# A change to a kernel

A Trainium2 kernel in Tile. Each change is traced through the code before it is run; then its result is given, and at the end why.

## The inputs

From the reference program:

~~~python
D_MODEL = 1024
BATCH = 1
SEQ = 1024
DEPTH = 2
CHUNK = 64
Q_BLOCK = 128
ATTN_WIDTH = D_MODEL // 2
RWKV_WIDTH = D_MODEL - ATTN_WIDTH
ATTN_HEADS = 4
ATTN_HEAD_DIM = ATTN_WIDTH // (2 * ATTN_HEADS)
ROT_DIM = ATTN_HEAD_DIM // 4
ROPE_THETA = 500000.0
SUBLN_EPS = 1e-5
RWKV_HEAD_SIZE = 64
RWKV_HEADS = RWKV_WIDTH // RWKV_HEAD_SIZE
W_LORA = max(32, int(round(1.8 * RWKV_WIDTH ** 0.5 / 32)) * 32)
A_LORA = max(32, int(round(1.8 * RWKV_WIDTH ** 0.5 / 32)) * 32)
G_LORA = max(32, int(round(0.6 * RWKV_WIDTH ** 0.8 / 32)) * 32)
GN_EPS = 64e-5
RWKV_IN = 3 * RWKV_WIDTH + W_LORA + A_LORA + G_LORA
IN_W = 3 * ATTN_WIDTH + RWKV_IN
N_EXPERT_GROUPS = 4
EXPERTS_PER_GROUP = 8
N_EXPERTS = N_EXPERT_GROUPS * EXPERTS_PER_GROUP
TOP_K = 2
D_EXPERT = D_MODEL // 4
ROW_BLOCK = 128
NORM_EPS = 1e-6
kernel_name = "hymba_diffattn_rwkv7_hmoe_adaln"
~~~

The reference program's inputs, by name, type and shape:

~~~text
x: float32 [1, 1024, 1024]
c: float32 [1, 1024]
positions: int32 [1, 1024]
ada_w: float32 [2, 1024, 6144]
ada_b: float32 [2, 6144]
norm1_g: float32 [2, 1024]
norm2_g: float32 [2, 1024]
w_in: float32 [2, 1024, 3232]
w_out: float32 [2, 1024, 1024]
attn_lambda: float32 [2, 4, 64]
attn_subln_g: float32 [2, 128]
rwkv_shift_mu: float32 [2, 1696]
rwkv_w0: float32 [2, 512]
rwkv_w_up: float32 [2, 32, 512]
rwkv_a0: float32 [2, 512]
rwkv_a_up: float32 [2, 32, 512]
rwkv_g_up: float32 [2, 96, 512]
rwkv_k_k: float32 [2, 512]
rwkv_k_a: float32 [2, 512]
rwkv_r_k: float32 [2, 8, 64]
rwkv_lnx_g: float32 [2, 512]
rwkv_lnx_b: float32 [2, 512]
moe_w_group: float32 [2, 1024, 4]
moe_b_group: float32 [2, 4]
moe_w_router: float32 [2, 1024, 32]
moe_b_router: float32 [2, 32]
moe_w_gate: float32 [2, 32, 1024, 256]
moe_w_up: float32 [2, 32, 1024, 256]
moe_w_down: float32 [2, 32, 256, 1024]
final_g: float32 [1024]
~~~

## The kernel

This version passes the check below. Parts that the changes do not touch are left out, as marked.

~~~python
import itertools
import math
from contextlib import ExitStack
import numpy as np
import concourse.bass as bass
import concourse.tile as tile
from concourse import mybir
from concourse._compat import with_exitstack
F32 = mybir.dt.float32
F32R = mybir.dt.float32r
BF16 = mybir.dt.bfloat16
I32 = mybir.dt.int32
AF = mybir.ActivationFunctionType
OP = mybir.AluOpType
AX = mybir.AxisListType
PSUM = bass.MemoryType.PSUM
DRAM = bass.MemoryType.DRAM
T = 1024
D = 1024
NT = 8
NK = 8
L = 2
IN_W = 3232
RW0 = 1536
# ... lines 25 to 31 left out
INV_FREQ = [float(np.float32(500000.0) ** np.float32(-i / 16.0)) for i in range(0, 16, 2)]
class Trunk:
# ... lines 34 to 40 stand in the diff
        return self.tc.tile_pool(**kw)
    def rsqrt(self, pool, x, n, eps, scale, name):
# ... lines 43 to 49 left out
        for _ in range(3):
# ... lines 51 to 54 left out
    def dump(self, name, src):
        if name in self.dbg:
            self.nc.sync.dma_start(self.dbg[name], src)
# ... lines 58 to 131 left out
    def conditioning(self, work, psum):
# ... lines 133 to 135 left out
        pt = psum.tile([128, 8], F32, name="c_ps", tag="aa")
        nc.tensor.transpose(pt, crow, self.ident[0:8, 0:8])
        cc = work.tile([128, 8], F32, name="c_cm")
        nc.vector.tensor_copy(cc, pt)
        th = work.tile([128, 8], F32, name="c_th")
        nc.scalar.activation(th, cc, AF.Tanh, scale=0.5)
        nc.vector.tensor_scalar(th, th, 0.5, 0.5, op0=OP.mult, op1=OP.add)
        nc.vector.tensor_mul(cc, cc, th)
        self.crep = self.cst.tile([128, 8, 32], F32, name="crep")
        nc.vector.tensor_copy(self.crep, cc[:, :, None].to_broadcast([128, 8, 32]))
        for l in range(L):
            self.mrow[l] = self.dram.tile([12, 4, 128], F32, name=f"mrow{l}")
            self.mv[l] = self.cst.tile([128, 16], F32, name=f"mv{l}")
# ... lines 149 to 170 stand in the diff
                pt = psum.tile([128, 128], F32, name="ada_t", tag="aa")
                nc.tensor.transpose(pt, mE, self.ident)
                nc.vector.tensor_copy(self.mv[l][:, 4 * b:4 * b + 4], pt[:, 0:128:32])
            else:
                nc.scalar.dma_start(self.mrow[l][b], mE.rearrange("(j r) n -> j r n", r=32)[:, 0, :])
            yield
    def mod_row(self, l, j):
        return self.mrow[l].rearrange("b j n -> (b j n)")[1024 * j:1024 * j + 1024]
    def params(self, l, work, psum):
# ... lines 180 to 182 left out
        def put(r0, n, src):
            q.dma_start(rows[r0:r0 + n], src.rearrange("(t p) -> t p", p=128))
# ... lines 185 to 196 left out
        ps = psum.tile([128, 42], F32, name="prow_ps", tag="aa")
# ... lines 198 to 215 left out
    def norm1(self, l, tile_of, work, psum):
# ... lines 217 to 221 left out
        for g in range(2):
# ... lines 223 to 239 left out
            for k in range(NK):
                pt = psum.tile([128, 4, 128], F32, name="n1_t", tag="aa")
                for i in range(4):
                    nc.tensor.transpose(pt[:, i, :], xs[i][:, k * 128:(k + 1) * 128], self.ident)
                tmp = work.tile([128, 512], F32, name="n1_tmp", tag="n1_tmp", bufs=2)
                nc.scalar.activation(tmp, pt.rearrange("p a b -> p (a b)"), AF.Identity,
                                     bias=self.mv[l][:, k:k + 1], scale=g1[:, k:k + 1])
                hi, lo = self.hh[k][:, 512 * g:512 * g + 512], self.hl[k][:, 512 * g:512 * g + 512]
                (nc.scalar.copy if k % 2 else nc.vector.tensor_copy)(hi, tmp)
                nc.vector.tensor_tensor(lo, tmp, hi.bitcast(F32), op=OP.subtract)
    def store_h(self):
        for g in range(2):
            for k in range(NK):
                for j, x in enumerate((self.hh[k], self.hl[k])):
                    self.nc.scalar.dma_start(self.hd[4 * g:4 * g + 4, :, j, k, :].rearrange("t p n -> p t n"),
                                           x[:, 512 * g:512 * g + 512].bitcast(F32).rearrange("p (t n) -> p t n", n=128))
    def split_w(self, wp, srcs, n, tag, k0=0, nk=NK, bufs=None, raw=None):
        nc = self.nc
        if raw is None:
            raw = wp.tile([128, nk, n], F32, name=f"{tag}_raw", tag=f"{tag}_raw", bufs=2)
        for off, src in srcs:
            m = src.shape[1]
            nc.sync.dma_start(raw[:, :, off:off + m], src[128 * k0:128 * (k0 + nk)].rearrange("(k p) n -> p k n", p=128))
        hi = wp.tile([128, nk, n], F32R, name=f"{tag}_hi", tag=f"{tag}_hi", bufs=bufs)
        lo = wp.tile([128, nk, n], F32R, name=f"{tag}_lo", tag=f"{tag}_lo", bufs=bufs)
# ... lines 265 to 271 stand in the diff
        for s in range(2):
            sl = slice(512 * s, 512 * s + 512)
            for k in range(NK):
# ... lines 275 to 280 stand in the diff
        nc.scalar.activation(dst, ps[0:rows], AF.Identity, bias=0.0, scale=self.omu[0:rows, m:m + 1])
        nc.vector.scalar_tensor_tensor(dst[:, 1:T], ps[0:rows, 0:T - 1], self.mu[0:rows, m:m + 1], dst[:, 1:T],
                                       op0=OP.mult, op1=OP.add)
    def first_weights(self, l, stack, side):
        w_in = self.a["w_in"][l]
        wp = stack.enter_context(self.pool(name=f"wA{l}", bufs=2, side=side))
        wl1 = self.split_w(wp, [(0, w_in[:, 3136:3232]), (96, w_in[:, 3072:3104])], 128, "wa")
        wl2 = wp.tile([128, NK, 32], F32, name="wa2", bufs=1)
        self.nc.sync.dma_start(wl2, w_in[:, 3104:3136].rearrange("(k p) n -> p k n", p=128))
        wk = self.split_w(wp, [(0, w_in[:, RW0 + 512:RW0 + 640])], 128, "wa")
        self.wA = wp, wl1, wl2, wk
    def rwkv_a(self, l, psum, side, beside):
        nc, a = self.nc, self.a
        w_in = a["w_in"][l]
        with ExitStack() as s:
            rp = s.enter_context(self.pool(name="rA", bufs=1, side=side))
            ep = s.enter_context(self.pool(name="eA", bufs=1, side=side))
            if self.wA is None:
                self.first_weights(l, s, side)
            wp, wl1, wl2, wk = self.wA
# ... lines 301 to 310 stand in the diff
            nc.scalar.activation(self.sg[0:96], l1[0:96], AF.Tanh, scale=0.5)
            nc.vector.tensor_scalar(self.sg[0:96], self.sg[0:96], 0.5, 0.5, op0=OP.mult, op1=OP.add)
            nc.scalar.activation(l1[96:128], l1[96:128], AF.Tanh)
            p2 = psum.tile([128, T], F32, name="pj2", tag="pj")
            for s_ in range(2):
                sl = slice(512 * s_, 512 * s_ + 512)
                for i in range(2):
                    for j, h in enumerate((self.hh, self.hl)):
                        for q in range(4):
                            nc.tensor.matmul(p2[32 * q:32 * q + 32, sl], wl2[:, 2 * q + i, :], h[2 * q + i][:, sl].bitcast(F32),
                                             start=(i == 0 and j == 0), stop=(i == 1 and j == 1), tile_position=(0, 32 * q))
# ... lines 322 to 327 left out
                nc.scalar.dma_start(a_up[32 * q:32 * q + 32], a["rwkv_a_up"][l])
            self.store_h()
# ... lines 330 to 336 stand in the diff
            self.spill = []
            self.bsum = self.lay.tile([128, 4, 8, 2], F32, name="bsum", tag="bsum")
            for hp in range(4):
                krv(hp)
                sp = {n: self.dram.tile(sh, F32, name=f"sp_{n}{hp}", tag=f"sp_{n}{hp}_{l}") for n, sh in (
                    ("z", [128, 3, 2, 8, 128]), ("av", [128, 2, 8, 128]), ("dr", [128, 2, 16, 64]))}
# ... lines 343 to 348 stand in the diff
                if hp == 2:
                    next(sv, None)
    def rwkv_half(self, l, hp, half, rp, ep, psum, krv, l1, l2, w_up, a_up, sp):
        nc = self.nc
        H = 512
        tk = slice(H * half, H * half + H)
        c8 = slice(8 * half, 8 * half + 8)
        def tl(name, shape=None, pool=rp):
            return pool.tile(shape or [128, H], F32, name=name, tag=name)
# ... lines 358 to 360 left out
        avt, z = tl("avt", [128, 2, 4, 128]), tl("z", [128, 3, 2, 4, 128])
        arv, bkb, rk = tl("arv", [128, 4, 8, 64]), tl("bkb", [128, 2, 8, 64]), tl("rk")
        bk, P, u, kk, ta, th = tl("bk", [128, 2, 8, 64]), tl("P"), tl("u"), tl("kk"), tl("ta"), tl("th")
        sq = tl("sq", pool=ep)
        nc.scalar.activation(sq, k, AF.Square, scale=self.k_k[:, hp:hp + 1])
        nb = psum.tile([128, H], F32, name="nb", tag="m2")
        nc.tensor.matmul(nb, self.bd.rearrange("p a b -> p (a b)"), sq, start=True, stop=True)
        nv, nrm = tl("nv", pool=ep), tl("nrm", pool=ep)
# ... lines 369 to 377 left out
        nc.scalar.activation(th, zw, AF.Tanh, bias=self.hw0[:, hp:hp + 1], scale=0.5)
        nc.scalar.activation(ta, za, AF.Tanh, bias=self.ha0[:, hp:hp + 1], scale=0.5)
        nc.vector.tensor_scalar(th, th, 1.0, None, op0=OP.add)
# ... lines 381 to 413 left out
        for src, dst in ((bkb, z[:, 0]), (arv[:, 2:4], avt)):
            for j in range(2):
                x = src[:, j].rearrange("p c t -> p (c t)")
                ps = psum.tile([128, 4, 128], F32, name="tp", tag="aa")
# ... lines 418 to 436 left out
        for hp, blk, ps, rs in blocks():
# ... lines 438 to 442 left out
        tmp = work.tile([128, 32, 32], F32, name="sv_m", tag=tags[2], bufs=1)
# ... lines 444 to 450 left out
        for hp, blk, ps, rs in blocks():
# ... lines 452 to 460 left out
        for hp in range(4):
# ... lines 462 to 479 left out
    def rwkv_front(self, t, pool, psum):
# ... lines 481 to 483 left out
        lo = [slice(64 * p, 64 * p + 32) for p in range(2)]
        up = [slice(64 * p + 32, 64 * p + 64) for p in range(2)]
# ... lines 486 to 491 left out
        ps = psum.tile([128, 8, 32], F32, name="rb_q", tag="rb")
# ... lines 493 to 498 left out
        ps = psum.tile([128, 8, 64], F32, name="rb_x", tag="rb")
# ... lines 500 to 504 left out
        ps = psum.tile([128, 8, 32], F32, name="rb_t", tag="rb")
# ... lines 506 to 522 left out
        for par in range(2):
            ps = psum.tile([128, 4, 2, 64], F32, name="rb_m", tag="rb")
            for i in range(4):
                for h in range(2):
                    o = slice(64 * h, 64 * h + 64)
                    nc.tensor.matmul(ps[o, i], w[rows[par], 2 * i + h, :], zz[rows[par], :, 0, i, o], start=True, stop=True,
                                     tile_position=(64 * par, 64 * h))
# ... lines 530 to 533 left out
        for par in range(2):
            ps = psum.tile([128, 4, 64], F32, name="rb_g", tag="rb")
            for i in range(4):
                for j in range(2):
                    for h in range(2):
                        o = slice(64 * h, 64 * h + 64)
                        nc.tensor.matmul(ps[o, i], zz[rows[par], 0, j, i, o], e[rows[par], 3 - 2 * j, i, o], start=(j == 0), stop=(j == 1),
                                         tile_position=(64 * par, 64 * h))
            nc.scalar.copy(ggp[:, par], ps)
            yield
    def rwkv_back(self, hp, half, t, pool, psum):
# ... lines 545 to 566 left out
        ps = psum.tile([128, 4, 128], F32, name="rb_y", tag="rb")
        for i in range(4):
            for h in range(2):
                n = slice(64 * h, 64 * h + 64)
                for j in range(3):
                    for par in range(2):
                        o = slice(64 * par, 64 * par + 64)
                        if j == 0:
                            nc.tensor.matmul(ps[o, i, n], mr[:, 1, 2 * i + par, :], sb[:, 2 * i + par, n], start=True, stop=False,
                                             tile_position=(0, 64 * par))
                        else:
                            nc.tensor.matmul(ps[o, i, n], zz[o, 1, j - 1, i, n], e[o, 5 - 2 * j, i, n], start=False, stop=(j == 2),
                                             tile_position=(64 * par, 64 * par))
        nc.scalar.copy(y, ps)
        yield
# ... lines 582 to 591 left out
        cs = slice(128 * hp, 128 * hp + 128)
        bo = e[:, 1]
        bs = self.bsum[:, hp, 4 * half:4 * half + 4].rearrange("p t h -> p (t h)").unsqueeze(2).to_broadcast([128, 8, 64])
# ... lines 595 to 599 left out
        ps = psum.tile([128, 4, 128], F32, name="rb_gt", tag="rb")
        for i in range(4):
# ... lines 602 to 608 stand in the diff
        self.states = pool.tile([128, 9, 128], F32, name="b_sb")
        nc.gpsimd.memset(self.states, 0.0)
        units = [(hp, half) for hp in range(4) for half in range(2)]
        tiles = {0: self.rwkv_load(l, *units[0], pool)}
        back = iter(())
        for u in range(len(units) + 1):
            if u + 1 < len(units):
                tiles[u + 1] = self.rwkv_load(l, *units[u + 1], pool)
            front = self.rwkv_front(tiles[u], pool, psum) if u < len(units) else iter(())
            live = [back, front]
            while live:
# ... lines 620 to 624 left out
                if live:
                    yield
            if u < len(units):
                back = self.rwkv_back(*units[u], tiles.pop(u), pool, psum)
    def attn_consts(self, l, work, tmp):
        nc, a = self.nc, self.a
        li = lambda_init_of(l)
        tmp = tmp.tile([128, T], F32, name="lam_v", tag="at_wt", bufs=1)
# ... lines 633 to 645 left out
    def qkv(self, l, h, pool, small, keep, psum, spare=None):
        nc = self.nc
        w_in = self.a["w_in"][l]
        raw = [None] * 4
        if spare is not None:
            raw[2:] = [spare.tile([128, T], F32, name=f"wb_raw{q}", tag=f"at_p{q}")[:, 0:768].rearrange("p (k n) -> p k n", k=2) for q in range(2)]
# ... lines 652 to 658 left out
        for t in range(NT):
# ... lines 660 to 665 left out
            for k in range(NK):
                hi, lo = w[k // 2]
# ... lines 668 to 705 left out
        qs, ks, kl, _ = self.stacks[h]
        mx = pool.tile([128, 2, 2], F32, name="at_mx", tag="at_mx")
# ... lines 708 to 767 left out
    def attn_finish(self, pend, pool, psum, st):
# ... lines 769 to 774 left out
        if t % 4 == 3:
# ... lines 776 to 778 left out
            (nc.gpsimd if h == 3 else nc.sync).dma_start(self.ad[t // 4][:, :, 128 * h:128 * h + 128], hs["o"])
    def late_params(self, l, work):
        nc, a = self.nc, self.a
        self.lnx = work.tile([128, 2, 512], F32, name="lnx", tag="lnx")
        nc.scalar.dma_start(self.lnx[:, 0, :], a["rwkv_lnx_g"][l].partition_broadcast(128))
        nc.scalar.dma_start(self.lnx[:, 1, :], a["rwkv_lnx_b"][l].partition_broadcast(128))
        self.g_up = work.tile([96, 512], F32, name="g_up", tag="g_up")
        nc.scalar.dma_start(self.g_up, a["rwkv_g_up"][l])
    def out_proj(self, l, x_src, pool, psum, side, wside, early):
        nc, a = self.nc, self.a
        w_out = a["w_out"][l]
        with ExitStack() as s:
            wp = s.enter_context(self.pool(name="wO", bufs=8, side=wside))
            tp = s.enter_context(self.pool(name="tO", bufs=2, side=side))
            bc = s.enter_context(self.pool(name="bcO", bufs=1, side=side))
            w = {}
            for half in range(2):
                for q in range(4):
# ... lines 797 to 808 stand in the diff
                nc.sync.dma_start(br[:, 4:36], a["moe_b_router"][l].partition_broadcast(128))
            st = {}
            def begin(t):
                mt = tp.tile([128, D], F32, name="mt", tag="mt")
                nc.sync.dma_start(mt, self.ad[t // 4][:, t % 4, :])
                pt = psum.tile([128, 8, 128], F32, name="mT_ps", tag="mT")
                for k in range(NK):
                    nc.tensor.transpose(pt[:, k, :], mt[:, 128 * k:128 * k + 128], self.ident)
                hi = tp.tile([128, 8, 128], F32R, name="mT_hi", tag="mT_hi")
                lo = tp.tile([128, 8, 128], F32R, name="mT_lo", tag="mT_lo")
                nc.scalar.copy(hi, pt)
                nc.vector.tensor_tensor(lo, pt, hi.bitcast(F32), op=OP.subtract)
                st[t] = (hi, lo)
            def product(t):
                nc.sync.dma_start(self.xm[:, t, :], x_src(t))
                hi, lo = st[t]
                po = psum.tile([128, D], F32, name="po", tag="po", bufs=2)
                for half in range(2):
                    for k in range(NK):
                        whi, wlo = w[half, k // 2]
                        o = po[:, 512 * half:512 * half + 512]
                        nc.tensor.matmul(o, hi[:, k, :], whi[:, k % 2, :], start=(k == 0), stop=False)
# ... lines 831 to 833 left out
            def finish(t):
                po = st.pop(t)
                xm = self.xm[:, t, :]
                junk = tp.tile([128, D], F32, name="n2_j", tag="n2_j", bufs=1)
                nc.vector.tensor_tensor(junk, po, gt1, op=OP.mult)
                nc.vector.tensor_add(xm, xm, junk)
                ss = tp.tile([128, 1], F32, name="n2_ss", tag="n2_ss")
                nc.scalar.activation(junk, xm, AF.Square, accum_out=ss)
                rs = self.rsqrt(tp, ss, 1, NORM_EPS, 1.0 / D, "n2")
                h2 = tp.tile([128, D], F32, name="h2", tag="h2")
                nc.vector.scalar_tensor_tensor(h2, xm, rs, g2, op0=OP.mult, op1=OP.mult)
                (nc.vector if t == NT - 1 else nc.gpsimd).tensor_tensor(h2, h2, sh2, op=OP.add)
                nc.gpsimd.dma_start(self.h2d[128 * t:128 * t + 128, :], h2)
                pl = psum.tile([128, 36], F32, name="pl", tag="pl")
                h2T = tp.tile([128, 8, 128], F32, name="h2T", tag="h2T")
                for g in range(2):
                    pt = psum.tile([128, 4, 128], F32, name="h2T_ps", tag="h2T")
                    for k in range(4):
                        nc.tensor.transpose(pt[:, k, :], h2[:, 512 * g + 128 * k:512 * g + 128 * k + 128], self.ident)
                    nc.scalar.copy(h2T[:, 4 * g:4 * g + 4, :], pt)
                for k in range(NK):
                    nc.tensor.matmul(pl, h2T[:, k, :], wr[:, k, :], start=(k == 0), stop=(k == NK - 1))
                nc.vector.tensor_add(self.lg[:, t, :], pl, br)
            self.route_init(pool)
            for step in range(NT + 2):
                if step < NT:
# ... lines 860 to 865 stand in the diff
                        if step >= 5:
                            self.route_rank(step - 5, tp, psum)
                        self.route_select(step - 3, tp)
                if step == 1:
                    vectors()
                if step == 2:
                    early()
            self.route_rank(6, tp, psum)
# ... lines 874 to 877 left out
            self.route_tables(self.R["tab"], slice(0, 32), tp)
    def route_init(self, keep):
        nc = self.nc
        def tl(name, shape, dt=F32):
            return keep.tile(shape, dt, name="r_" + name)
        R = self.R = {n: tl(n, sh) for n, sh in (
# ... lines 884 to 891 left out
    def route_select(self, t, w):
        nc, R = self.nc, self.R
        tt = slice(t, t + 2)
        def tl(name, n):
            return w.tile([128, 2, n], F32, name="r_" + name, tag="r_" + name, bufs=1)
# ... lines 897 to 926 left out
    def route_rank(self, t, w, psum):
# ... lines 928 to 936 left out
        tmp = w.tile([128, 2, 2, 32], F32, name="r_tmp", tag="r_tmp", bufs=1)
# ... lines 938 to 944 left out
        for j, n in enumerate(("code", "wt")):
# ... lines 946 to 958 left out
        nc.vector.tensor_single_scalar(self.idx_g[:, dst], self.idx_s[:, dst], 1, op=OP.arith_shift_right)
        nc.vector.tensor_copy(self.wsl[:, dst], tab[:, n:2 * n])
# ... lines 961 to 967 stand in the diff
        nb_i = tl("nb_i", [128, 32], I32)
        nc.vector.tensor_scalar(nb_i, cnt, 127.0, None, op0=OP.add)
        nc.vector.tensor_single_scalar(nb_i, nb_i, 7, op=OP.arith_shift_right)
        nb = tl("nb", [128, 32])
        nc.vector.tensor_copy(nb, nb_i)
        nc.vector.tensor_scalar(nb, nb, -1.0, 0.0, op0=OP.add, op1=OP.max)
        oe = tl("oe", [128, 32])
        nc.vector.tensor_tensor_scan(oe, ones[:, 0:32], nb, 0.0, op0=OP.mult, op1=OP.add)
# ... lines 976 to 983 stand in the diff
        nc.vector.tensor_tensor(in1, in1, io[0:1, None, 0:32].to_broadcast([1, 15, 32]), op=OP.mult)
        ebf = tl("ebf", [1, 16])
# ... lines 986 to 992 stand in the diff
        nc.vector.tensor_reduce(os2, tmp, axis=AX.X, op=OP.add)
        rk = R["rk"].rearrange("p t c -> p (t c)").unsqueeze(2)
        bi = tl("bi", [128, 16, 1], I32)
        nc.vector.tensor_copy(bi, rk)
        nc.vector.tensor_single_scalar(bi, bi, 7, op=OP.arith_shift_right)
        bf = tl("bf", [128, 16, 1])
        nc.vector.tensor_copy(bf, bi)
        rm = tl("rm", [128, 16, 1])
        nc.vector.scalar_tensor_tensor(rm, bf, -128.0, rk, op0=OP.mult, op1=OP.add)
        ov = tl("ov", [128, 16, 1])
# ... lines 1003 to 1011 stand in the diff
        pv = psum.tile([128, 32], F32, name="ro_pv", tag="ro")
        for i in range(16):
            orr = w.tile([128, 128], F32, name="ro_or", tag="ro_or", bufs=2)
# ... lines 1015 to 1063 stand in the diff
                hT = xp.tile([128, 2, 128], F32, name="hT", tag="hT")
                nc.vector.tensor_copy(hT, pt)
# ... lines 1066 to 1109 stand in the diff
        nc.sync.dma_start(y, self.yd.rearrange("(t c) d -> t c d", c=2)[128 * t:128 * t + 128])
        xm = self.xm[:, t, :]
# ... lines 1112 to 1114 left out
    def final(self, pool):
        nc = self.nc
        fg = pool.tile([128, D], F32, name="fg", bufs=1)
        nc.scalar.dma_start(fg, self.a["final_g"].partition_broadcast(128))
        for t in range(NT):
            xm = self.sum_of(t, pool)
            o = pool.tile([128, D], F32, name="f_o", tag="f_o", bufs=3)
            ss = pool.tile([128, 1], F32, name="f_ss", tag="f_ss", bufs=2)
            nc.scalar.activation(o, xm, AF.Square, accum_out=ss)
            rs = self.rsqrt(pool, ss, 1, NORM_EPS, 1.0 / D, "fin")
            nc.vector.scalar_tensor_tensor(o, xm, rs, fg, op0=OP.mult, op1=OP.mult)
            nc.scalar.dma_start(self.out[0, 128 * t:128 * t + 128, :], o)
    def tables(self, work, psum):
        self.clear_tinv(work)
        yield
# ... lines 1130 to 1134 left out
    def layer(self, l, x_src):
        nc = self.nc
        here, there = (("left", "right"), ("right", "left"))[l % 2]
        self.use_params(l)
        self.h2d = self.dram.tile([T, D], F32, name=f"h2d{l}")
        self.yd = self.dram.tile([2 * T, D], F32, name=f"yd{l}")
        self.ad = [self.dram.tile([128, 4, D], F32, name=f"ad{l}{g}") for g in range(2)]
        psum = self.psum
        with ExitStack() as s:
            more = iter(())
            if l == 0:
                wpool = s.enter_context(self.pool(name="adaw", bufs=3, side=here))
                work = s.enter_context(self.pool(name="adax", bufs=1, side=here))
                more = itertools.chain(self.tables(work, psum), self.modulation(0, range(4, 12), wpool, work, psum, 2),
                                       *(self.modulation(j, range(12), wpool, work, psum, 2) for j in range(1, L)))
            def beside(n):
                for _ in range(n):
                    next(more, None)
            self.rwkv_a(l, psum, here, beside)
            for _ in more:
                pass
        self.stack.close()
        self.mix(l, here, there)
        sx = ExitStack()
        mx = sx.enter_context(self.pool(name=f"xm{l}", bufs=1, side=here))
        self.xm = mx.tile([128, 8, D], F32, name="xm")
        self.lg = mx.tile([128, 8, 36], F32, name="lg")
# ... lines 1162 to 1178 stand in the diff
            def tile_of(t):
                return self.sum_of(t, self.norm_pool)
            self.start(l + 1, there, tile_of)
# ... lines 1182 to 1184 left out
        with ExitStack() as s:
            self.final(s.enter_context(self.pool(name="fin", bufs=1)))
# ... lines 1187 to 1189 left out
    def mix(self, l, here, there):
        with ExitStack() as s:
            ps_rw = s.enter_context(self.pool(name=f"psR{l}", bufs=2, space=PSUM))
            psum = s.enter_context(self.pool(name=f"psB{l}", bufs=2, space=PSUM))
            qp = s.enter_context(self.pool(name=f"qkv{l}", bufs=1, side=there))
            qsm = s.enter_context(self.pool(name=f"qsm{l}", bufs=1, side=there))
            stk = [s.enter_context(self.pool(name=f"stk{l}{i}", bufs=1, side=there)) for i in range(2)]
            atp = s.enter_context(self.pool(name=f"at{l}", bufs=2, side=here))
            work = s.enter_context(self.pool(name=f"b{l}", bufs=1, side=here))
# ... lines 1199 to 1207 left out
            def beside(n):
                for _ in range(n):
                    next(rw, None)
# ... lines 1211 to 1223 left out
    def start(self, l, side, tile_of, before=None):
        self.stack = ExitStack()
        self.big = self.stack.enter_context(self.pool(name=f"big{l}", bufs=1, side=side))
        self.psum = self.stack.enter_context(self.pool(name=f"psA{l}", bufs=2, space=PSUM))
# ... lines 1228 to 1259 left out
        x_src = lambda t: self.a["x"][0, 128 * t:128 * t + 128, :]
# ... lines 1261 to 1283 left out
~~~

## The check

Each version is built for the chip and then run in the instruction-level simulator with its race detector on. The run must end, and the outputs must be finite and agree with the reference within bounds. A version can fail by a data race, a semaphore race, a deadlock, NaN or inf, wrong values, a read of memory that it has not written, or a refusal by the build. The simulator fills memory that was never written with NaN and refuses most reads of bytes that still belong to an earlier tile. Tile gives a tile its slot at its first write; tiles of one tag take their slots in the order in which the code first writes them, while other ready work may be reordered; a deadlock over slots is found when the kernel is built.

## Change 1, to the kernel above

~~~diff
--- before.py
+++ after.py
@@ -34,7 +34,7 @@
     def __init__(self, ctx, tc, a, out, dbg=None, layers=L):
         self.layers = layers
         self.ctx, self.tc, self.nc, self.a, self.out, self.dbg = ctx, tc, tc.nc, a, out, dbg or {}
-    RW_STEPS = (1, 2, 2, 3, 4)
+    RW_STEPS = (1, 2, 2, 4, 4)
     def pool(self, **kw):
         if kw.get("space") is not DRAM:
             kw["reuse_waits"] = "tile"
@@ -149,22 +149,22 @@
     def modulation(self, l, blocks, wpool, work, psum, nk):
         nc, a = self.nc, self.a
         for b in blocks:
-            ws = []
-            for q in range(8 // nk):
-                w = wpool.tile([128, nk, 512], F32, name="ada_w", tag="ada_w")
-                src = a["ada_w"][l][128 * nk * q:128 * nk * (q + 1), b * 512:(b + 1) * 512]
-                nc.sync.dma_start(w, src.rearrange("(k p) n -> p k n", p=128))
-                ws.append(w)
             if b % 4 == 0:
                 bias = work.tile([128, 4, 128], F32, name="ada_bias", tag="ada_bias")
                 src = a["ada_b"][l][512 * b:512 * b + 2048].rearrange("(b j n) -> j b n", j=4, n=128)
                 for j in range(4):
                     nc.gpsimd.dma_start(bias[32 * j:32 * j + 32], src[j].partition_broadcast(32))
             ps = psum.tile([128, 128], F32, name="ada_ps", tag="aa")
-            for k in range(8):
-                for j in range(4):
-                    nc.tensor.matmul(ps[32 * j:32 * j + 32, :], self.crep[:, k, :], ws[k // nk][:, k % nk, j * 128:(j + 1) * 128],
-                                     start=(k == 0), stop=(k == 7), tile_position=(0, 32 * j))
+            for q in range(8 // nk):
+                if q:
+                    yield
+                w = wpool.tile([128, nk, 512], F32, name="ada_w", tag="ada_w")
+                src = a["ada_w"][l][128 * nk * q:128 * nk * (q + 1), b * 512:(b + 1) * 512]
+                nc.sync.dma_start(w, src.rearrange("(k p) n -> p k n", p=128))
+                for i in range(nk):
+                    for j in range(4):
+                        nc.tensor.matmul(ps[32 * j:32 * j + 32, :], self.crep[:, nk * q + i, :], w[:, i, j * 128:(j + 1) * 128],
+                                         start=(q + i == 0), stop=(q == 8 // nk - 1 and i == nk - 1), tile_position=(0, 32 * j))
             mE = work.tile([128, 128], F32, name="modE", tag="modE", bufs=2)
             nc.vector.tensor_add(mE, ps, bias[:, b % 4, :])
             if b < 4:
@@ -265,7 +265,7 @@
         nc.vector.tensor_copy(hi, raw)
         nc.gpsimd.tensor_tensor(lo, raw, hi.bitcast(F32), op=OP.subtract)
         return hi, lo
-    def proj_cm(self, w, psum):
+    def proj_cm(self, w, psum, beside):
         nc = self.nc
         hi, lo = w
         ps = psum.tile([128, T], F32, name="pj", tag="pj")
@@ -275,6 +275,8 @@
                 nc.tensor.matmul(ps[:, sl], hi[:, k, :], self.hh[k][:, sl], start=(k == 0), stop=False)
                 nc.tensor.matmul(ps[:, sl], hi[:, k, :], self.hl[k][:, sl], start=False, stop=False)
                 nc.tensor.matmul(ps[:, sl], lo[:, k, :], self.hh[k][:, sl], start=False, stop=(k == NK - 1))
+                if k % 3 == 0:
+                    beside(1)
         return ps
     def shift_mix(self, dst, ps, m, rows=128):
         nc = self.nc
@@ -301,10 +303,8 @@
             self.wA = None
             self.scan_constants(rp)
             def wtile(c0):
-                w = self.split_w(wp, [(0, w_in[:, c0:c0 + 128])], 128, "wa")
-                beside(4)
-                return w
-            p1 = self.proj_cm(wl1, psum)
+                return self.split_w(wp, [(0, w_in[:, c0:c0 + 128])], 128, "wa")
+            p1 = self.proj_cm(wl1, psum, beside)
             l1 = ep.tile([128, T], F32, name="l1")
             self.shift_mix(l1, p1, 12)
             self.sg = self.lay.tile([128, T], F32, name="sg", tag="sg")
@@ -330,7 +330,7 @@
             proj = {}
             def krv(hp):
                 for i, (c0, m) in enumerate(((512, 4), (0, 0), (1024, 8))):
-                    ps = self.proj_cm(wk if hp == i == 0 else wtile(RW0 + c0 + 128 * hp), psum)
+                    ps = self.proj_cm(wk if hp == i == 0 else wtile(RW0 + c0 + 128 * hp), psum, beside)
                     x = rp.tile([128, T], F32, name=("kT", "rT", "vT")[i], bufs=1)
                     self.shift_mix(x, ps, m + hp)
                     proj[hp, i] = x
@@ -343,6 +343,7 @@
                 self.spill.append(sp)
                 for half in range(2):
                     self.rwkv_half(l, hp, half, rp, ep, psum, [proj[hp, i] for i in range(3)], l1, l2, w_up, a_up, sp)
+                    beside(3)
                 if hp == 1:
                     sv = self.solve(l, 0, ep, ("sv_n", "sv_t", "sv_m"), nc.vector)
                     next(sv)
@@ -602,7 +603,7 @@
             tl = 4 * half + i
             nc.tensor.matmul(ps[:, i, :], self.sg[0:96, 128 * tl:128 * tl + 128], self.g_up[:, cs], start=True, stop=True)
         nc.vector.tensor_mul(y, y, ps)
-        nc.sync.dma_start(self.ad[half][:, :, 512 + 128 * hp:640 + 128 * hp], y)
+        (nc.gpsimd if hp == 3 else nc.sync).dma_start(self.ad[half][:, :, 512 + 128 * hp:640 + 128 * hp], y)
         yield
     def rwkv_b(self, l, pool, psum):
         nc = self.nc
@@ -797,12 +798,11 @@
                     w[half, q] = self.split_w(wp, [(0, w_out[:, 512 * half:512 * half + 512])], 512, "wo", k0=2 * q, nk=2)
             gt1, sh2, g2 = (bc.tile([128, D], F32, name=n) for n in ("gt1", "sh2", "g2"))
             wr, br = bc.tile([128, NK, 36], F32, name="wr"), bc.tile([128, 36], F32, name="br")
+            n2 = tp.tile([128, D], F32, name="n2g", tag="n2_j", bufs=1)
             def vectors():
                 for m, j in ((gt1, 2), (g2, 4), (sh2, 3)):
                     nc.gpsimd.dma_start(m, self.mod_row(l, j).partition_broadcast(128))
-                n2 = tp.tile([128, D], F32, name="n2g", tag="n2_j", bufs=1)
                 nc.sync.dma_start(n2, a["norm2_g"][l].partition_broadcast(128))
-                nc.vector.scalar_tensor_tensor(g2, g2, 1.0, n2, op0=OP.add, op1=OP.mult)
                 nc.sync.dma_start(wr[:, :, 0:4], a["moe_w_group"][l].rearrange("(k p) n -> p k n", p=128))
                 nc.sync.dma_start(wr[:, :, 4:36], a["moe_w_router"][l].rearrange("(k p) n -> p k n", p=128))
                 nc.sync.dma_start(br[:, 0:4], a["moe_b_group"][l].partition_broadcast(128))
@@ -860,6 +860,8 @@
                     begin(step)
                 if 0 <= step - 1 < NT:
                     product(step - 1)
+                if step == 2:
+                    nc.vector.scalar_tensor_tensor(g2, g2, 1.0, n2, op0=OP.add, op1=OP.mult)
                 if 0 <= step - 2 < NT:
                     finish(step - 2)
                     if step % 2:
@@ -961,7 +963,7 @@
     def route_overflow(self, w, psum):
         nc, R = self.nc, self.R
         def tl(name, shape, dt=F32):
-            return w.tile(shape, dt, name="ro_" + name)
+            return w.tile(shape, dt, name="ro_" + name, bufs=1)
         io, ones = R["io"], R["ones"]
         cnt = psum.tile([128, 32], F32, name="r_cnt", tag="ro")
         nc.tensor.matmul(cnt, ones, R["acc"][:, 8, :], start=True, stop=True)
@@ -976,8 +978,8 @@
         os_ = tl("os", [128, 32])
         nc.vector.tensor_sub(os_, oe, nb)
         b15 = io[0:1, 0:15].unsqueeze(2).to_broadcast([1, 15, 32])
-        in1 = tl("in1", [1, 15, 32])
-        in2 = tl("in2", [1, 15, 32])
+        big = [w.tile([128, 1024], F32, name="ro_big", tag="ro") for _ in range(2)]
+        in1, in2 = (x[0:1, 0:480].rearrange("p (b e) -> p b e", e=32) for x in big)
         nc.vector.tensor_tensor(in1, os_[0:1, None, :].to_broadcast([1, 15, 32]), b15, op=OP.is_le)
         nc.vector.tensor_tensor(in2, oe[0:1, None, :].to_broadcast([1, 15, 32]), b15, op=OP.is_gt)
         nc.vector.tensor_mul(in1, in1, in2)
@@ -986,7 +988,7 @@
         nc.vector.tensor_reduce(ebf[:, 1:16].unsqueeze(2), in1, axis=AX.X, op=OP.add)
         nc.vector.tensor_copy(ebf[:, 0:1], oe[0:1, 31:32])
         nc.vector.tensor_copy(self.ovf, ebf)
-        tmp = tl("tmp", [128, 16, 32])
+        tmp = big[0][:, 512:1024].rearrange("p (t e) -> p t e", e=32)
         os2 = tl("os2", [128, 16, 1])
         oh = R["oh"].rearrange("p t c e -> p (t c) e")
         nc.vector.tensor_tensor(tmp, oh, os_[:, None, :].to_broadcast([128, 16, 32]), op=OP.mult)
@@ -1003,9 +1005,9 @@
         nc.vector.tensor_scalar(ov, bf, 0.0, -1000.0, op0=OP.is_equal, op1=OP.mult)
         nc.vector.scalar_tensor_tensor(bf, bf, -1.0, os2, op0=OP.add, op1=OP.add)
         nc.vector.tensor_add(bf, bf, ov)
-        o1 = tl("o1", [128, 16, 16])
+        o1 = big[0][:, 512:768].rearrange("p (t b) -> p t b", b=16)
         nc.vector.tensor_tensor(o1, io[:, None, 0:16].to_broadcast([128, 16, 16]), bf.to_broadcast([128, 16, 16]), op=OP.is_equal)
-        oc = tl("oc", [128, 16, 2, 16])
+        oc = big[1][:, 512:1024].rearrange("p (t j b) -> p t j b", j=2, b=16)
         for j, n in enumerate(("code", "wt")):
             x = R[n].rearrange("p t c -> p (t c)").unsqueeze(2).to_broadcast([128, 16, 16])
             nc.vector.tensor_tensor(oc[:, :, j, :], o1, x, op=OP.mult)
@@ -1015,49 +1017,84 @@
             nc.vector.tensor_scalar(orr, io, rm[:, i, :], None, op0=OP.is_equal)
             nc.tensor.matmul(pv, orr, oc[:, i].rearrange("p a b -> p (a b)"), start=(i == 0), stop=(i == 15))
         self.route_tables(pv, slice(32, 48), w)
-    def weight_tiles(self, wp):
-        return wp.tile([128, NK, 512], F32, name="w_gu", tag="w_gu"), wp.tile([128, 2, D], F32, name="w_d", tag="w_d")
-    def expert_weights(self, l, e, tiles):
-        nc = self.nc
-        ix = e if isinstance(e, int) else bass.ds(e, 1)
-        def src(n):
-            w = self.a[n][l, ix]
-            return (w if isinstance(e, int) else w[0]).rearrange("(k p) n -> p k n", p=128)
-        g, d = tiles
-        nc.sync.dma_start(g[:, :, 0:256], src("moe_w_gate"))
-        nc.sync.dma_start(g[:, :, 256:512], src("moe_w_up"))
-        nc.sync.dma_start(d, src("moe_w_down"))
-        return tiles
-    def moe(self, l, wp, w0, side, psum):
+    def first_tiles(self, wp):
+        self.raw = [wp.tile([128, 4, 512], F32, name=f"w_gu{i}") for i in range(2)]
+        self.wd = [wp.tile([128, 2, D], F32, name="w_d0")]
+    def more_tiles(self, wp):
+        self.parts = [[wp.tile([128, 4, 512], F32R, name=f"w_{n}{i}") for n in ("lo", "hi")] for i in (2, 1, 0)][::-1]
+        self.raw += [wp.tile([128, 4, 512], F32, name=f"w_gu{i}") for i in range(2, 5)]
+        self.wd += [wp.tile([128, 2, D], F32, name=f"w_d{i}") for i in range(1, 3)]
+    def expert_source(self, l, e, n):
+        w = self.a[n][l, e if isinstance(e, int) else bass.ds(e, 1)]
+        return (w if isinstance(e, int) else w[0]).rearrange("(k p) n -> p k n", p=128)
+    def load_gu(self, l, i, e):
+        for half in range(2):
+            g = self.raw[(2 * i + half) % 5]
+            for j, n in enumerate(("moe_w_gate", "moe_w_up")):
+                self.nc.sync.dma_start(g[:, :, 256 * j:256 * j + 256], self.expert_source(l, e, n)[:, 4 * half:4 * half + 4])
+    def load_d(self, l, i, e):
+        self.nc.sync.dma_start(self.wd[i % 3], self.expert_source(l, e, "moe_w_down"))
+    def split_expert(self, i):
+        nc = self.nc
+        for half in range(2):
+            raw = self.raw[(2 * i + half) % 5]
+            lo, hi = self.parts[(2 * i + half) % 3]
+            nc.scalar.copy(hi, raw)
+            nc.vector.tensor_tensor(lo, raw, hi.bitcast(F32), op=OP.subtract)
+    def moe(self, l, side, psum):
         nc, tc = self.nc, self.tc
         with ExitStack() as s:
             xp = s.enter_context(self.pool(name="xE", bufs=2, side=side))
             gt2 = xp.tile([128, D], F32, name="gt2", bufs=1)
-            nc.scalar.dma_start(gt2, self.mod_row(l, 5).partition_broadcast(128))
-            xg = [xp.tile([128, D], F32, name=f"xg{i}", bufs=1) for i in range(3)]
+            xg = [xp.tile([128, D], F32, name=f"xg{i}", bufs=1) for i in range(2)]
             for x in xg:
                 nc.gpsimd.memset(x, 0.0)
             scat = []
             def gather(e):
-                nc.gpsimd.indirect_dma_start(out=xg[e % 3], out_offset=None, in_=self.h2d,
+                nc.gpsimd.indirect_dma_start(out=xg[e % 2], out_offset=None, in_=self.h2d,
                                              in_offset=bass.IndirectOffsetOnAxis(ap=self.idx_g[:, e:e + 1], axis=0),
                                              bounds_check=T - 1, oob_is_err=False)
-            def up(e, w):
-                x = xg[e % 3]
+            def transposed(e):
+                x = xg[e % 2]
                 pt = psum.tile([128, 8, 128], F32, name="xT_ps", tag="xT", bufs=1)
                 for k in range(NK):
                     nc.tensor.transpose(pt[:, k, :], x[:, 128 * k:128 * k + 128], self.ident)
-                xT = xp.tile([128, 8, 128], F32, name="xT", tag="xT")
-                nc.scalar.copy(xT, pt)
-                ph = psum.tile([128, 512], F32, name="h_ps", tag="h", bufs=2)
-                for k in range(NK):
-                    nc.tensor.matmul(ph, xT[:, k, :], w[0][:, k, :], start=(k == 0), stop=(k == NK - 1))
+                return pt
+            def prepare(e):
+                pt = transposed(e)
+                hi = xp.tile([128, 8, 128], F32R, name="xT_hi", tag="xT_hi")
+                lo = xp.tile([128, 8, 128], F32R, name="xT_lo", tag="xT_lo")
+                nc.scalar.copy(hi, pt)
+                nc.vector.tensor_tensor(lo, pt, hi.bitcast(F32), op=OP.subtract)
+                return hi, lo
+            def hidden(ph):
                 th = xp.tile([128, 256], F32, name="th", tag="th")
                 nc.scalar.activation(th, ph[:, 0:256], AF.Tanh, scale=0.5)
                 nc.vector.scalar_tensor_tensor(th, th, 1.0, ph[:, 0:256], op0=OP.add, op1=OP.mult)
                 nc.vector.tensor_mul(th, th, ph[:, 256:512])
                 return th
-            def down(e, w, th):
+            def up(e, x):
+                hi, lo = x
+                ph = psum.tile([128, 512], F32, name="h_ps", tag="h", bufs=2)
+                for k in range(NK):
+                    wlo, whi = self.parts[(2 * e + k // 4) % 3]
+                    nc.tensor.matmul(ph, hi[:, k, :], whi[:, k % 4, :], start=(k == 0), stop=False)
+                    nc.tensor.matmul(ph, lo[:, k, :], whi[:, k % 4, :], start=False, stop=False)
+                    nc.tensor.matmul(ph, hi[:, k, :], wlo[:, k % 4, :], start=False, stop=(k == NK - 1))
+                return hidden(ph)
+            def prepare_late(e):
+                pt = transposed(e)
+                nc.scalar.copy(late[e % 2], pt)
+                return late[e % 2]
+            def late_tiles():
+                return [xp.tile([128, 8, 128], F32, name="xT", tag="ro") for _ in range(2)]
+            def up_late(e, x):
+                ph = psum.tile([128, 512], F32, name="h_ps", tag="h", bufs=2)
+                for k in range(NK):
+                    nc.tensor.matmul(ph, x[:, k, :], self.raw[(2 * e + k // 4) % 5][:, k % 4, :], start=(k == 0), stop=(k == NK - 1))
+                return hidden(ph)
+            def down(e, th):
+                w = self.wd[e % 3]
                 pt = psum.tile([128, 2, 128], F32, name="hT_ps", tag="hT", bufs=1)
                 for k in range(2):
                     nc.tensor.transpose(pt[:, k, :], th[:, 128 * k:128 * k + 128], self.ident)
@@ -1066,44 +1103,61 @@
                 po = psum.tile([128, D], F32, name="y_ps", tag="y", bufs=1)
                 for half in range(2):
                     for k in range(2):
-                        nc.tensor.matmul(po[:, 512 * half:512 * half + 512], hT[:, k, :], w[1][:, k, 512 * half:512 * half + 512],
+                        nc.tensor.matmul(po[:, 512 * half:512 * half + 512], hT[:, k, :], w[:, k, 512 * half:512 * half + 512],
                                          start=(k == 0), stop=(k == 1))
-                yo = xp.tile([128, D], F32, name="yo", tag="yo")
+                yo = xp.tile([128, D], F32, name="yo", tag="yo", bufs=1)
                 nc.vector.scalar_tensor_tensor(yo, po, self.wsl[:, e:e + 1], gt2, op0=OP.mult, op1=OP.mult)
                 st = nc.gpsimd.indirect_dma_start(out=self.yd, out_offset=bass.IndirectOffsetOnAxis(ap=self.idx_s[:, e:e + 1], axis=0),
                                                   in_=yo, in_offset=None, bounds_check=2 * T - 1, oob_is_err=False)
                 for o in scat:
                     tc.declare_no_dep(st.ins, o.ins, reason="every slot holds another row")
                 scat.append(st)
-            prev = None
             gather(0)
             gather(1)
+            late = late_tiles()
+            x, prev = prepare_late(0), None
             for e in range(32):
-                if e >= len(w0):
-                    w0.append(self.expert_weights(l, e, w0[0] if e % 4 == 0 else self.weight_tiles(wp)))
-                w = w0[e]
-                if e + 2 < 32:
-                    gather(e + 2)
-                th = up(e, w)
+                th = up_late(e, x) if e < 2 else up(e, x)
+                if e + 1 < 32:
+                    if e + 1 >= 2:
+                        self.split_expert(e + 1)
+                    if e + 2 < 32:
+                        gather(e + 2)
+                    x = prepare_late(1) if e == 0 else prepare(e + 1)
+                if e == 0:
+                    nc.sync.dma_start(gt2, self.mod_row(l, 5).partition_broadcast(128))
+                    self.load_gu(l, 2, 2)
                 if prev is not None:
                     down(*prev)
-                prev = (e, w, th)
+                prev = (e, th)
+                for i in (() if e == 0 else (3, 4) if e == 1 else (e + 3,)):
+                    if i < 32:
+                        self.load_gu(l, i, i)
+                if e + 2 < 32:
+                    self.load_d(l, e + 2, e + 2)
                 if e == 2:
                     self.route_overflow(xp, psum)
             def overflow(b):
                 eb = nc.sync.value_load(self.ovf[0:1, b + 1:b + 2], min_val=0, max_val=31)
-                self.expert_weights(l, eb, ow[b % 2])
-                gather(32 + b)
-            ow = [w0[0], self.weight_tiles(wp)]
+                self.load_gu(l, 32 + b, eb)
+                self.load_d(l, 32 + b, eb)
+            late = late_tiles()
+            gather(32)
+            gather(33)
             overflow(0)
             down(*prev)
+            x = prepare_late(32)
             n = nc.values_load(self.ovf[0:1, 0:1], min_val=0, max_val=15)
             with ExitStack() as ifs:
                 for b in range(15):
                     ifs.enter_context(tc.If(n > b))
+                    if b + 2 < 15:
+                        gather(34 + b)
                     if b + 1 < 15:
                         overflow(b + 1)
-                    down(32 + b, ow[b % 2], up(32 + b, ow[b % 2]))
+                    down(32 + b, up_late(32 + b, x))
+                    if b + 1 < 15:
+                        x = prepare_late(33 + b)
     def sum_of(self, t, pool):
         nc = self.nc
         y = pool.tile([128, 2, D], F32, name="cy", tag="cy", bufs=4)
@@ -1162,17 +1216,18 @@
         if l == 0 and "mixed" in self.dbg:
             [nc.sync.dma_start(self.dbg["mixed"][:, 4 * g:4 * g + 4], self.ad[g]) for g in range(2)]
         se = ExitStack()
-        w0 = [self.weight_tiles(se.enter_context(self.pool(name=f"wF{l}", bufs=1, side=here)))]
+        self.first_tiles(se.enter_context(self.pool(name=f"wF{l}", bufs=1, side=here)))
         with ExitStack() as s:
             psum = s.enter_context(self.pool(name=f"psC{l}", bufs=1, space=PSUM))
-            self.out_proj(l, x_src, mx, psum, here, there, lambda: self.expert_weights(l, 0, w0[0]))
+            self.out_proj(l, x_src, mx, psum, here, there, lambda: (self.load_gu(l, 0, 0), self.load_d(l, 0, 0)))
         if l == 0:
             self.dump("xm", self.xm)
         with ExitStack() as s:
             psum = s.enter_context(self.pool(name=f"psE{l}", bufs=1, space=PSUM))
-            wp = s.enter_context(self.pool(name=f"wE{l}", bufs=3, side=there))
-            w0 += [self.expert_weights(l, e, self.weight_tiles(wp)) for e in range(1, 4)]
-            self.moe(l, wp, w0, here, psum)
+            self.more_tiles(s.enter_context(self.pool(name=f"wE{l}", bufs=1, side=there)))
+            self.load_gu(l, 1, 1)
+            self.load_d(l, 1, 1)
+            self.moe(l, here, psum)
         se.close()
         if l + 1 < self.layers:
             x1d = self.dram.tile([T, D], F32, name=f"x1d{l}")
~~~

### Trace

1. Hunks in order.
- `RW_STEPS`: one count 3 to 4; its use is left out.
- `modulation`: each `ada_w` load sits beside its matmuls, with a `yield` between q steps while `ada_ps` (PSUM tag "aa") is open.
- `proj_cm`, `wtile`, `krv`: `beside(1)` at k = 0, 3, 6; `beside(4)` removed; `beside(3)` after each `rwkv_half`.
- `rwkv_back`: store of `y` on gpsimd for hp 3.
- `out_proj`: `n2` declared earlier; the `g2` update moved to step 2.
- `route_overflow`: `bufs=1`; two `big` tiles of SBUF tag "ro" hold in1, in2, tmp, o1, oc.
- MoE: rings `raw` (5), `wd` (3), `parts` (3); `xg` 3 to 2; `late` tiles on tag "ro"; `yo` one slot; gathers moved.
- `layer`: pools `wF`, `wE` with `bufs=1`.

2. Generator steps. `tables` yields at least once; its tail is left out. Each block yields 4 times with nk = 2 (q = 1, 2, 3, end). Tag "aa", in `psA` with `bufs=2`, takes `ada_ps` and, in `rwkv_half`, `tp`. Can an open `ada_ps` starve `tp`? Blocks 4 to 11 of layer 0 allocate only `ada_ps`. It holds one slot and `tp` rotates through the other, each `tp` being read out before the next is written. For layer 1, b < 4, `ada_t` is allocated with no `yield` after the `tensor_add` that releases `ps`. At most two "aa" tiles are live, so no slot cycle forms.

3. Accumulation across the yield. `start=(q + i == 0)` holds once per quadrant j; `stop` at q = 3, i = 1; k = 2q + i runs 0 to 7. Interleaved `pj`, `nb`, `tp` writes go to other live tiles, hence other banks. The Trainium skill, "PSUM — Partial Sum Buffer", states that a first matmul clears bits only in its bank and its quadrants, so the group survives. `ada_w` has 3 slots and one tile per step, read at once. `for _ in more: pass` drains the rest.

4. `n2`. Tag "n2_j" has one slot. `n2` is written in `vectors()` at the end of step 1. At step 2 the update reads `n2` and `g2` before `finish(0)` writes `junk`. `finish(0)` then uses the updated `g2`. The slot passes in write order.

5. `route_overflow` views. in1 and in2 use columns 0:480 of partition 0; tmp is 16·32 = 512 columns at `big[0][:, 512:1024]`. o1 (256 columns) overwrites tmp after `tensor_reduce(os2, tmp)`. oc is 16·2·16 = 512 columns of `big[1]`. Each region is written before it is read, all on VectorE.

6. Tag "ro" in `xp` (`bufs=2`), each tile 4 KiB per partition. First `late` pair: written by `prepare_late(0)` and `prepare_late(1)`, last read in `up_late(1)`. The `big` pair is written at e = 2, after that. The second `late` pair: `late[0]` is written by `prepare_late(32)`, after route_overflow ends. `late[1]` is first written inside `If(n > 0)` by `prepare_late(33)`. The Trainium skill does not say how the builder treats a first write inside `If`. Every read of it (b = 1, 3, …) is nested under that write.

7. `raw` ring, slots (2i + half) % 5: expert 0 uses 0,1; expert 1 uses 2,3; 2 uses 4,0; 3 uses 1,2; 4 uses 3,4; 5 uses 0,1; 6 uses 2,3.
- e = 0: `up_late(0)` reads 0,1, then `load_gu(2)` writes 4,0.
- e = 1: `up_late(1)` reads 2,3; `split_expert(2)` reads 4,0; loads 3 (1,2) and 4 (3,4) follow.
- e = 2: split 3 reads 1,2; load 5 writes 0,1. Expert 4 in 3,4 is intact.
- e = 3: split 4 reads 3,4; load 6 writes 2,3. Expert 5 is intact.
- e = 28: split 29, load 31 into 2,3; expert 30 sits in 0,1. e = 30 splits 31.
Each load follows the last read of what it overwrites.

8. `parts`, (2i + half) % 3: expert 2 uses 1,2; expert 3 uses 0,1. `split_expert(e + 1)` is traced after `up(e)`, and `up` indexes `(2 * e + k // 4) % 3` with `wlo, whi` in the order of `("lo", "hi")`. Writer and reader agree. float32r tiles are written by ScalarE and VectorE, not by a DMA, so no casting DMA lands on the sync queue.

9. `wd` ring. At e, `down(e - 1)` reads slot (e − 1) % 3, then `load_d(e + 2)` writes (e + 2) % 3, the same slot, after it. At e = 0 it fills the fresh slot 2. After the loop `overflow(0)` writes `wd[32 % 3 = 2]`, last read by `down(29)`; `down(31)` reads `wd[1]`. In the `If` chain `load_d(33 + b)` and `down(32 + b)` differ by one slot. For `raw`, block 32 uses 4,0, 33 uses 1,2, 34 uses 3,4: loading 33 + b never touches the slots of 32 + b.

10. `xg` ring. `prepare_late(0)` reads `xg[0]` before the loop; at e, `gather(e + 2)` writes `xg[e % 2]`, read already for e, and the prepare reads the other. `gather(32)`, `gather(33)` follow `prepare(30)`, `prepare(31)`. At b, `gather(34 + b)` overwrites block 32 + b, already transposed. Highest index: 46, inside the 32:48 that `route_tables(pv, slice(32, 48), w)` fills at e = 2. `gt2` is loaded at e = 0; first read is `down(0)` at e = 1.

11. Scatters with one `yo` slot. The next `yo` write waits for the previous scatter's release, which serialises and cannot cycle.

12. Space per partition in the MoE. `wF`: 2·8 + 8 = 24 KiB, as before (16 + 8). `wE`: parts 6·8 = 48, raw 24, wd 16, total 88 KiB against 72. `xE`: gt2 4, xg 8, xT_hi and xT_lo 16, "ro" 8, th 2, hT 2, yo 4, ro_or 1, small tiles about 1: 46 KiB. Before: gt2 4, xg 12, xT 8, yo 8, th and hT 4, doubled route tiles about 20: 56 KiB. Net growth about 6 KiB. With `xm` 32 and `lg` 1.1 the visible sum is about 191 KiB of roughly 208; `cst`, `lay` and the route tiles are left out, so the total cannot be formed. `wF` is also live in `out_proj`, unchanged in size. PSUM tags in `psE` are unchanged: xT 2, h 2, hT 1, y 2, ro 1, 8 banks.

13. Precision. Three float32r products drop only lo·lo; experts 0, 1 and overflow blocks stay fp32.

14. Weighing. No fault follows from the printed lines. The riskiest new access is `load_gu(l, 4, 4)` overwriting `raw[4]` at e = 1, closed by `self.split_expert(e + 1)` standing before it. Open risks are SBUF space and the first write of `late[1]` inside `If`, both build matters. The forecast is a pass.

Verdict before the run: it passes the check (chance of passing: 69 in 100).

### Result

The version passed the check.

## Why change 1 passed

A near version deadlocked:

~~~text
DeadlockException: Deadlock detected!
Tile xT_12441 (needed by I-12386, BassTileConditionalBlock from kernel.py::1144) is waiting for a slot of tag 'ro' of pool 'xE' (bufs=2); all of that tag's slots are held by xT_12313, xT_12384.
If the tiles on a line above must be live at the same time, raise bufs= for their tag or give some of them another tag.
  line 1326, in kernel: with tile.TileContext(nc, schedule_with_timeline_sim=True) as tc:
~~~

From that version to this one (the hunks that bear on the fault; 5 others are left out):

~~~diff
--- before.py
+++ after.py
@@ -1084,7 +1085,8 @@
             def prepare_late(e):
                 pt = transposed(e)
-                x = xp.tile([128, 8, 128], F32, name="xT", tag="ro")
-                nc.scalar.copy(x, pt)
-                return x
+                nc.scalar.copy(late[e % 2], pt)
+                return late[e % 2]
+            def late_tiles():
+                return [xp.tile([128, 8, 128], F32, name="xT", tag="ro") for _ in range(2)]
             def up_late(e, x):
                 ph = psum.tile([128, 512], F32, name="h_ps", tag="h", bufs=2)
@@ -1134,8 +1139,10 @@
                     self.route_overflow(xp, psum)
             def overflow(b):
-                gather(32 + b)
                 eb = nc.sync.value_load(self.ovf[0:1, b + 1:b + 2], min_val=0, max_val=31)
                 self.load_gu(l, 32 + b, eb)
                 self.load_d(l, 32 + b, eb)
+            late = late_tiles()
+            gather(32)
+            gather(33)
             overflow(0)
             down(*prev)
~~~

The fragile place is SBUF tag "ro" of pool `xE` (`bufs=2`) inside the nested `ifs.enter_context(tc.If(n > b))` chain. The transposed block for b + 1 is written at the end of level b and read one level deeper.

The near version ran `x = xp.tile([128, 8, 128], F32, name="xT", tag="ro")` on every `prepare_late` call. The message says a conditional block, I-12386, needs xT_12441 while xT_12313 and xT_12384 hold both slots. These are likely the tiles of blocks 34, 32 and 33. Tile 32 is read inside the outer `If`, and tile 33 is read inside the block that asks for the third slot.

The rule comes from the message and from Tile scheduling an `If` as one unit. The block needs its slot before it starts, and the holders are likely released only when blocks end.

This version calls `late = late_tiles()` before the chain and writes `nc.scalar.copy(late[e % 2], pt)`. Only two "ro" tiles serve all 15 blocks, so no third slot is requested. `th`, `hT` and `yo` are still allocated inside the chain, but each is written and last read within one level. A chip run: not run.

The trace in hindsight. Step 6 examined the deciding tiles but left the `If` question open and did not see that the fixed pair avoids a third slot request. Step 14 named the `raw[4]` overwrite as riskiest; the near run points to tag "ro".

Step 5 is false in "all on VectorE": `oc` is read by `nc.tensor.matmul(pv, orr, oc[:, i]...)` on TensorE.

The ring indices of steps 7 to 10 and the sums of step 12 (88, 46, 56, 191 KiB, 8 banks) recount correctly. Steps 2 and 12 rested on left-out lines. The pass settles, for the build, that SBUF fits and that the first write of `late[1]` inside `If` is accepted.

To carry over. When a change hands a tile from one level of a nested `tc.If` chain to the next, check whether each level allocates a fresh tile of the tag, and count tiles read inside still-open blocks as likely holding their slots against `bufs`.
